# A change to a kernel

A Trainium2 kernel in raw Bass. Each change is traced through the code before it is run; then its result is given, and at the end why.

## The inputs

From the reference program:

~~~python
D_MODEL = 1024
BATCH = 1
SEQ = 512
DEPTH = 2
N_EVEN = (DEPTH + 1) // 2
N_ODD = DEPTH // 2
MEM_LEN = 256
NORM_EPS = 1e-6
MLA_HEADS = 8
MLA_NOPE = 64
MLA_ROPE = 32
MLA_QK = MLA_NOPE + MLA_ROPE
MLA_V = 64
MLA_Q_RANK = 384
MLA_KV_RANK = 256
ROPE_BASE = 10000.0
Q_BLOCK = 128
RW_HEADS = 8
RW_HEAD = 64
RW_DIM = RW_HEADS * RW_HEAD
RW_DECAY_LORA = 64
RW_AAA_LORA = 64
RW_GATE_LORA = 128
RW_LN_EPS = 64e-5
MLA_IN = MLA_Q_RANK + MLA_KV_RANK + MLA_ROPE
RW_IN = 3 * RW_DIM + RW_DECAY_LORA + RW_AAA_LORA + RW_GATE_LORA
EVEN_IN = MLA_IN + RW_IN
EVEN_MIX = MLA_HEADS * MLA_V + RW_DIM
SSM_INNER = 2 * D_MODEL
SSM_HEAD = 64
SSM_HEADS = SSM_INNER // SSM_HEAD
SSM_GROUPS = 4
SSM_STATE = 128
SSM_CONV = 4
SSM_CHUNK = 256
SSM_CONV_DIM = SSM_INNER + 2 * SSM_GROUPS * SSM_STATE
ODD_IN = SSM_INNER + SSM_CONV_DIM + SSM_HEADS
X_HEADS = 4
X_HEAD = 128
X_DIM = X_HEADS * X_HEAD
FFN_HIDDEN = -((-8 * D_MODEL) // (3 * 256)) * 256
CHUNK = 64
HEAD_DIM = 64
H_SPARSE = 8
def setup_inputs(seed=0):
    out = dict(first_inputs(seed))
    for name, value in second_inputs(seed + 1).items():
        if name != "x":
            out[name + "_2"] = value
    return out
def setup_inputs(seed=0):
    import zlib
    import numpy as np
    out = dict(_drawn_inputs(seed))
    spreads = {}
    factors = {'mla_q_norm': 6.497,
     'mla_kv_norm': 4.877,
     'mla_q_hnorm': 6.539,
     'mla_k_hnorm': 7.034,
     'rw_a0': 2.773,
     'rw_ln_b': 4.328,
     'ssm_conv_b': 2.854,
     'xa_norm_x': 6.011,
     'xa_norm_mem': 4.43,
     'xa_q_hnorm': 6.008,
     'xa_k_hnorm': 6.376,
     'mod_b_2': 4.435,
     'norm1_g_2': 7.006,
     'norm2_g_2': 5.481,
     'forget_bias_2': 2.905,
     'conv_b_2': 8.0,
     'final_g_2': 2.729}
    for name, (base, spread) in spreads.items():
        noise = np.random.default_rng([zlib.crc32(name.encode()), seed]).standard_normal(out[name].shape)
        drawn = base * np.exp(spread * noise) if base else spread * noise
        out[name] = jnp.asarray(drawn.astype(out[name].dtype))
    for name, factor in factors.items():
        out[name] = (out[name] * factor).astype(out[name].dtype)
    return out
~~~

## The kernel

This version passes the check below. Parts that the changes do not touch are left out, as marked.

~~~python
from contextlib import ExitStack
import numpy as np
import concourse.bass as bass
from concourse import mybir
F32 = mybir.dt.float32
F32R = mybir.dt.float32r
I32 = mybir.dt.int32
ALU = mybir.AluOpType
ACT = mybir.ActivationFunctionType
AX = mybir.AxisListType.X
ds = bass.ds
P = 128
S = 512
ST = S // P
# ... lines 15 to 19 left out
MT = MEM // P
H_MLA, NOPE, ROPE, V_MLA = 8, 64, 32, 64
QK = NOPE + ROPE
Q_RANK, KV_RANK = 384, 256
RW = 512
# ... lines 25 to 30 left out
X_H, X_HD = 4, 128
FFN = 2816
FT = FFN // P
HD = 64
# ... lines 35 to 47 left out
class Job:
    def __init__(self, W, widths, col0=0, pair=0, tokens=0, parts=None):
        self.KT = W.shape[0] // P
        self.view = W.rearrange("(t p) n -> p t n", p=P)
        self.widths, self.tokens = list(widths), tokens
        self.parts = []
        at = col0
        for width in self.widths:
            if pair:
                self.parts.append([(0, at, width // 2), (width // 2, at + pair, width // 2)])
                at += width // 2
            else:
                self.parts.append([(0, at, width)])
                at += width
        if parts:
            self.parts = parts
    def tiles(self, c):
        return self.tokens or -(-self.widths[c] // P)
# ... lines 66 to 68 left out
class Link:
    def __init__(self, eng, sem):
        self.eng, self.sem, self.base, self.n = eng, sem, 0, 0
    def __call__(self, ins):
        self.mark(ins)
        self.wait()
    def mark(self, ins):
        self.n += 1
        ins.then_inc(self.sem, 1)
    def wait(self):
        self.eng.wait_ge(self.sem, self.base + self.n)
class K:
# ... lines 81 to 88 left out
        self.W = ctx.enter_context(nc.sbuf_tensor("work", [P, A_END - A_WORK], F32))
        assert nc.sbuf_base == work + 4 * (A_END - A_WORK)
        self.PS = ctx.enter_context(nc.psum_tensor("banks", [P, 8, 512], F32))
# ... lines 92 to 99 left out
        self.plan = []
# ... lines 101 to 145 left out
        self.plan = plan
# ... lines 147 to 156 left out
    def keep_busy(self, pe, bank, n):
        for _ in range(n):
            pe.matmul(self.PS[:, bank, 0:P], self.ident, self.ones, start=True, stop=True)
# ... lines 160 to 204 left out
class Stream:
    def __init__(self, k, jobs, halves_at, opening=(), beside=None, closing=(), idle_first=3, opened=0):
        self.idle_first, self.opened = idle_first, opened
# ... lines 208 to 217 left out
        first = jobs[0][0].slice0
# ... lines 219 to 328 left out
        link = Link(dve, self.step)
        self.walk(lambda s: None, lambda f, q, c: f.vector(dve, link, q, c), lambda f: f.rate,
                  self.beside.vector(dve, link, None, None) if self.beside else iter(()))
    def run(self):
        k = self.k
        with k.stage() as st:
            self.rounded, self.slice_done, self.tile_done, self.step = st.signals(4)
            parts = [*self.opening, *(finish for _job, finish, _hi, _lo in self.jobs), *self.closing]
# ... lines 337 to 363 left out
class Finish:
    flush, rate, after = None, 2, None
# ... lines 366 to 369 left out
    def ready(self, pe, c, t):
# ... lines 371 to 388 left out
    def __init__(self, dst, after=None, flush=None, side=None, beside=None):
        self.dst, self.after, self.flush, self.side, self.beside = dst, after, flush, side, beside
# ... lines 391 to 412 left out
    def __init__(self, T, src, hi, lo, after=None):
        self.T, self.src, self.hi, self.lo, self.after = T, src, hi, lo, after
# ... lines 415 to 433 left out
class Rms:
    def __init__(self, k, T, src, gain, halves, squares_at, n_squares, rows_at, tmp, n_tmp, dim, shift=None):
# ... lines 436 to 439 left out
        self.dim, self.tmp, self.n_tmp = dim, tmp, n_tmp
# ... lines 441 to 480 left out
        self.bank = bank
# ... lines 482 to 504 left out
    def rest(self, dve, t):
        dve.wait_ge(self.rounded, self.tiles(t + 1))
        src = self.tmp(t % self.n_tmp)
        if self.shift is None:
            ins = dve.tensor_tensor(self.lo(t), src, self.hi(t), ALU.subtract)
        else:
            ins = dve.scalar_tensor_tensor(out=self.lo(t), in0=src, scalar=self.shift(t), in1=self.hi(t), op0=ALU.add,
# ... lines 512 to 515 left out
        for _ in range(steps):
# ... lines 517 to 586 left out
class AddToX(Finish):
# ... lines 588 to 593 left out
        self.k, self.rms, self.gate, self.after, self.flush, self.rms_later = k, rms, gate, after, flush, rms_later
# ... lines 595 to 599 left out
    def first(self, c):
        return sum(self.job.tiles(i) for i in range(c))
# ... lines 602 to 639 left out
    def vector(self, dve, link, q, c):
        for j in range(self.job.tiles(c)):
            self.stream.await_tile(dve, q, j)
            x, bank = self.k.X[:, self.first(c) + j, :], self.stream.bank(q, j)
            if self.gate is None:
                ins = dve.tensor_tensor(x, bank, x, ALU.add)
            else:
                ins = dve.scalar_tensor_tensor(out=x, in0=bank, scalar=self.gate(self.first(c) + j), in1=x, op0=ALU.mult,
# ... lines 648 to 658 left out
class Rider:
    STEPS = DT + 3
    HALF = DT // 2
    def __init__(self, k, l, slot_at, sum_at):
        cc, bc = k.cols["c_2"], k.cols[f"mod_b_2{l}"]
        self.k, self.out, self.bias, self.x = k, k.mod[l], k.par[:, bc:bc + 48], k.par[:, cc:cc + DT]
        self.slot, self.sum = k.view(slot_at, DT, 512), k.view(sum_at, 512)
        self.W = k.dram["mod_w_2"][l].rearrange("(t p) n -> p t n", p=P)
# ... lines 667 to 681 left out
    def vector(self, dve, link, i, bank):
        for t in range(DT):
# ... lines 684 to 686 left out
            else:
# ... lines 688 to 690 left out
                ins = dve.scalar_tensor_tensor(out=self.sum, in0=self.slot[:, t, :], scalar=self.x[:, t:t + 1],
# ... lines 692 to 713 left out
class Gates(Finish):
    def __init__(self, G, forget, attend, index):
        self.index = index
        self.G, self.forget, self.attend = G, forget, attend
    def of(self, stream, job):
        super().of(stream, job)
        self.attend.gates = self
    def first(self, c):
        return sum(self.job.tiles(i) for i in range(c))
    def tensor(self, pe, c, t):
# ... lines 724 to 727 left out
        if (c, t) == (4, 1):
            self.attend.begin(pe)
    def scalar(self, act, q, c):
# ... lines 731 to 736 left out
        if c == 3:
            yield
            self.attend.begin_scalar(act)
# ... lines 740 to 742 left out
class Forget:
    LOW = 32
    def __init__(self, k, T, l, at, rows_at, pick_at):
        self.k, self.T, self.bias = k, T, k.bc[f"forget_bias{l}"].unsqueeze(1).to_broadcast([P, ST, 8])
# ... lines 747 to 749 left out
    def signals(self, st):
        self.step, self.ready, self.bent, self.summed, self.staged, self.turned, self.rounded, self.done = st.signals(8)
    def tensor(self, pe):
        pass
    def add_up(self, pe, bank):
        self.sum_bank = bank
        pe.wait_ge(self.ready, 3)
# ... lines 757 to 761 left out
    def scalar(self, act, q, c):
        act.wait_ge(self.ready, 1)
        act.activation(self.b, self.b, ACT.Exp).then_inc(self.bent, 1)
        act.wait_ge(self.ready, 2)
        act.activation(self.b, self.b, ACT.Ln).then_inc(self.bent, 1)
        yield
    def vector(self, dve, _link, q, c):
        self.link = link = Link(dve, self.step)
        link(dve.tensor_tensor(self.a, self.T[:, :, OFF_FF:OFF_FF + 8], self.bias, ALU.add))
        link(dve.tensor_scalar(self.b, self.a, -1.0, None, ALU.mult))
        dve.tensor_tensor(self.b, self.b, self.a, ALU.min).then_inc(self.ready, 1)
        dve.wait_ge(self.bent, 1)
        dve.tensor_scalar(self.b, self.b, 1.0, None, ALU.add).then_inc(self.ready, 1)
        dve.wait_ge(self.bent, 2)
        link(dve.tensor_scalar(self.a, self.a, 0.0, None, ALU.min))
        dve.tensor_tensor(self.a, self.a, self.b, ALU.subtract).then_inc(self.ready, 1)
        link.mark(dve.memset(self.sums, 0.0))
        dve.tensor_tensor(self.pick, self.k.ident[:, 0:8], self.k.ident[:, self.LOW:self.LOW + 8], ALU.add)
        yield
    def stage(self, dve):
        self.link.wait()
        dve.wait_ge(self.summed, 1)
        for first in (0, self.LOW):
# ... lines 785 to 800 left out
    def more(self, block):
        pass
# ... lines 803 to 805 left out
class Attend:
    opens = None
    QB, KB, SB, TB, OB = 2, 3, (6, 7), (0, 1), (4, 5)
    def __init__(self, k, heads, scale, work_at, hi, lo, dk, dv, key_tiles, ready, masked=False, idle_first=0):
        self.idle_first = idle_first
        self.k, self.heads, self.scale, self.hi, self.lo, self.ready = k, heads, scale, hi, lo, ready
        self.dk, self.dv, self.key_tiles, self.masked = dk, dv, key_tiles, masked
# ... lines 813 to 816 left out
        self.sm = [take(n) for _ in range(2)] if masked else None
# ... lines 818 to 825 left out
    def more(self, block):
        pass
    def begin_pool(self, pool):
        pass
# ... lines 830 to 841 left out
    def turn_q(self, pe, h):
        if h >= 1:
            pe.wait_ge(self.q_ready, h)
        for t in range(ST):
            m = pe.transpose(self.bank(self.QB)[0:self.dk, t * P:(t + 1) * P], self.heads[h].q[:, t, :], self.k.ident)
# ... lines 847 to 857 left out
    def await_scores_bank(self, pe, u):
        if u >= 2 and self.masked:
# ... lines 860 to 862 left out
    def scores(self, pe, u):
# ... lines 864 to 869 left out
        pe.matmul(self.bank(self.SB[u % 2])[:, 0:n], self.qT[h % 2][0:self.dk, t * P:(t + 1) * P],
# ... lines 871 to 879 left out
    def mix(self, pe, u):
# ... lines 881 to 885 left out
        for c in range(n):
            v = self.heads[h].v(c).unsqueeze(1).to_broadcast([P, self.per, self.dv])
# ... lines 888 to 892 left out
        for t in range(ST):
            m = pe.transpose(self.bank(self.KB)[:, t * P:(t + 1) * P], self.out_tiles[p % 2][:, t, :], self.k.ident)
        m.then_inc(self.o_turned, 1)
    def begin(self, pe):
        self.turn_q(pe, 0)
        self.turn_k(pe, 0)
    def first_scores(self, pe):
        self.scores(pe, 0)
        self.scores(pe, 1)
    def tensor(self, pe):
        self.k.keep_busy(pe, self.SB[0], self.idle_first)
        self.ready(pe)
        self.begin(pe)
        self.first_scores(pe)
        self.go_on(pe)
    def go_on(self, pe):
        H = len(self.heads)
        for u in range(self.units):
            h, t = divmod(u, ST)
            if t == 0 and h + 1 < H:
# ... lines 913 to 927 left out
        self.k.keep_busy(pe, self.TB[0], 6)
    def take_q(self, act, h):
# ... lines 930 to 932 left out
        act.activation(self.qT[h % 2][0:self.dk, :], self.bank(self.QB)[0:self.dk, :], ACT.Copy,
# ... lines 934 to 941 left out
    def exps(self, act, u):
# ... lines 943 to 946 left out
        src = self.sm[u % 2] if self.masked else self.bank(self.SB[u % 2])
# ... lines 948 to 982 left out
    def rest_q(self, dve, h):
        pass
    def rest_k(self, dve, h):
        pass
    def peak(self, dve, u):
# ... lines 988 to 991 left out
        scores = self.bank(self.SB[u % 2])[:, 0:n]
        if self.masked:
# ... lines 994 to 998 left out
    def invert(self, dve, link, u):
        dve.wait_ge(self.exped, u + 1)
        link.mark(dve.reciprocal(self.inv[:, u % 8:u % 8 + 1], self.total[:, u % 8:u % 8 + 1]))
    def out(self, dve, link, u):
# ... lines 1003 to 1007 left out
        link.wait()
# ... lines 1009 to 1015 left out
        link = Link(dve, self.step)
# ... lines 1017 to 1041 left out
class StackedHeads(Attend):
    ASIDE = 16
    def __init__(self, k, heads, scale, split_at, work_at, few_at, out_tiles, twice, hi, lo, aside):
        self.k, self.heads, self.scale, self.hi, self.lo, self.aside = k, heads, scale, hi, lo, aside
        self.dk = self.dv = HD
        self.key_tiles, self.masked, self.per = (lambda t: t + 1), True, 2
# ... lines 1048 to 1058 left out
    def twice(self, pool, dst, a):
        return pool.tensor_copy(dst.rearrange("p t (i d) -> p t i d", d=HD),
                                a.unsqueeze(2).to_broadcast([P, ST, 2, HD]))
# ... lines 1062 to 1107 left out
        bank, q = self.bank(self.SB[u % 2])[:, 0:n], slice(t * P, (t + 1) * P)
# ... lines 1109 to 1122 left out
    def take_q(self, act, h):
# ... lines 1124 to 1126 left out
        act.activation(self.qs[h % 2], self.bank(self.QB), ACT.Copy, scale=-self.scale).then_inc(self.q_rounded, 1)
# ... lines 1128 to 1147 left out
    def __init__(self, k, hid_hi, hid_lo, sg_at, rider, rider0, after=None, flush=None):
        self.k, self.hi, self.lo, self.after, self.flush = k, hid_hi, hid_lo, after, flush
# ... lines 1150 to 1202 left out
class Convolved(Finish):
    def __init__(self, k, l, tile0, hid_hi, hid_lo, cv_at, sg_at, after=None, flush=None):
        self.k, self.l, self.tile0, self.hi, self.lo, self.after, self.flush = k, l, tile0, hid_hi, hid_lo, after, flush
# ... lines 1206 to 1242 left out
    def vector(self, dve, link, q, c):
# ... lines 1244 to 1248 left out
        link.wait()
# ... lines 1250 to 1258 left out
        link.wait()
# ... lines 1260 to 1266 left out
class Mixed(Finish):
    def __init__(self, k, xbc, sg_at, after=None, flush=None, tile0=0, before=None):
        self.tile0, self.before = tile0, before
        self.k, self.xbc, self.sg, self.after, self.flush = k, xbc, k.view(sg_at, 4, S), after, flush
# ... lines 1271 to 1286 left out
        for _ in range(6):
# ... lines 1288 to 1297 left out
    def vector(self, dve, link, q, c):
        for lag in range(1, 4):
            for j in range(4):
# ... lines 1301 to 1305 left out
                ins = dve.scalar_tensor_tensor(out=v, in0=self.stream.bank(q, j)[:, 0:S - lag],
# ... lines 1307 to 1314 left out
            link.wait()
# ... lines 1316 to 1324 left out
    def __init__(self, k, y, sg_at, norms, after=None, flush=None):
        self.k, self.y, self.sg, self.norms, self.after, self.flush = k, y, k.view(sg_at, 4, S), norms, after, flush
# ... lines 1327 to 1364 left out
        for _ in range(self.rate * (self.SUM - 2)):
# ... lines 1366 to 1385 left out
    def __init__(self, G, after=None, flush=None):
        self.G, self.after, self.flush = G, after, flush
# ... lines 1388 to 1399 left out
    def __init__(self, G, first, hi, lo, after=None, flush=None):
        self.G, self.first, self.hi, self.lo, self.after, self.flush = G, first, hi, lo, after, flush
# ... lines 1402 to 1440 left out
def inverse_root(dve, link, v, r, t, done=None):
    link(dve.reciprocal(r, r))
    refine_root(dve, link, v, r, t, done)
def refine_root(dve, link, v, r, t, done=None):
    link(dve.scalar_tensor_tensor(out=t, in0=v, scalar=-0.5, in1=r, op0=ALU.mult, op1=ALU.mult))
    link(dve.tensor_tensor(t, t, r, ALU.mult))
    ins = dve.scalar_tensor_tensor(out=r, in0=t, scalar=1.5, in1=r, op0=ALU.add, op1=ALU.mult)
# ... lines 1448 to 1451 left out
def norm(k, src, T, group, dst, sq, n_sq, ones, dim, eps=EPS, width=S, gain=None, shift=None, r=None, eps_op=ALU.add):
# ... lines 1453 to 1457 left out
    with k.stage() as st:
# ... lines 1459 to 1463 left out
        def apply(dve, link, g):
            dve.wait_ge(root_ready, g + 1)
            inverse_root(dve, link, mean(g % 2), r(g % 2), r(2)[:, 0:width])
            for t in range(g * group, (g + 1) * group):
                if dst(t) is not src(t):
                    dve.wait_ge(sq_free, T if n_sq >= T else t + 1)
                if gain is None:
                    ins = dve.tensor_tensor(dst(t), src(t), r(g % 2), ALU.mult)
                else:
                    ins = dve.scalar_tensor_tensor(out=dst(t), in0=src(t), scalar=gain(t), in1=r(g % 2),
# ... lines 1474 to 1504 left out
def setup(k):
# ... lines 1506 to 1532 left out
    k.bc = {}
# ... lines 1534 to 1539 left out
        k.bc[name] = k.const(ap.shape[0])
# ... lines 1541 to 1544 left out
    k.cos = [k.const(ST, h) for h in HALF]
    k.sin = [k.const(ST, h) for h in HALF]
# ... lines 1547 to 1560 left out
    with k.stage() as st:
# ... lines 1562 to 1574 left out
        def _(sp):
# ... lines 1576 to 1580 left out
            for name, ap in bcast:
                sp.dma_start(k.bc[name], ap.partition_broadcast(P)).then_inc(small_in, 16)
# ... lines 1583 to 1588 left out
        def _(act):
# ... lines 1590 to 1595 left out
            for n in range(2):
                m = ST * HALF[n]
                act.wait_ge(ang_ready, 2 * n + 2)
                act.activation(k.sin[n].rearrange("p t h -> p (t h)"), red[n][:, 0:m], ACT.Sin).then_inc(sin_ready, 1)
                act.activation(k.cos[n].rearrange("p t h -> p (t h)"), turn[n][:, 0:m], ACT.Sin).then_inc(sin_ready, 1)
# ... lines 1601 to 1732 left out
def rotate(dve, link, v, first, half, cos, sin, tmp):
    shape = [P, ST, v.shape[2], half]
    n = ST * v.shape[2] * half
    x1, x2 = v[:, :, :, first:first + half], v[:, :, :, first + half:first + 2 * half]
    t = [tmp[:, i * n:(i + 1) * n].rearrange("p (t h d) -> p t h d", t=ST, d=half) for i in range(4)]
    for i, (x, table) in enumerate(((x1, cos), (x2, sin), (x2, cos), (x1, sin))):
        link.mark(dve.tensor_tensor(t[i], x, table.unsqueeze(2).to_broadcast(shape), ALU.mult))
        if i % 2:
            yield
    link.wait()
    link.mark(dve.tensor_tensor(x1, t[0], t[1], ALU.subtract))
    link.mark(dve.tensor_tensor(x2, t[2], t[3], ALU.add))
    yield
    link.wait()
# ... lines 1747 to 1770 left out
        self.tmp = k.view(at, 3, MEM)
# ... lines 1772 to 1776 left out
        for _ in range(self.idle):
# ... lines 1778 to 1783 left out
        for _ in range(self.idle):
# ... lines 1785 to 1800 left out
class HeadsNormed:
# ... lines 1802 to 1806 left out
        self.mean, self.tmp = tmp[:, tiles * H:2 * tiles * H], tmp[:, 0:tiles * H]
        self.dk, self.gain, self.shape = dk, gain, [P, tiles, H, dk]
# ... lines 1809 to 1811 left out
        for _ in range(5):
# ... lines 1813 to 1816 left out
    def vector(self, dve, link, c, taken):
# ... lines 1818 to 1828 left out
        dve.tensor_tensor(self.v, self.v, self.gain.unsqueeze(1).unsqueeze(1).to_broadcast(self.shape),
                          ALU.mult).then_inc(self.normed, 1)
        yield
class QueryRoots:
    def __init__(self, src, H, dk, rows, tmp, r):
# ... lines 1834 to 1837 left out
        self.sum, self.tmp = tmp[:, n:2 * n], tmp[:, 0:n]
        self.rest, self.shape = rows.rest_of_mean, [P, ST, H]
    def signals(self, st):
        self.summed, self.rooted = st.signals(2)
    def scalar(self, act, c):
        for _ in range(8):
            yield
        self.attend.begin_scalar(act)
# ... lines 1846 to 1849 left out
    def vector(self, dve, link, c, taken):
# ... lines 1851 to 1855 left out
        dve.tensor_tensor(sum_, self.rv, self.rest.unsqueeze(2).to_broadcast(self.shape), ALU.add).then_inc(self.summed, 1)
# ... lines 1857 to 1860 left out
        self.attend.peak(dve, 0)
        self.attend.peak(dve, 1)
        yield
class CrossAttend(Attend):
# ... lines 1865 to 1872 left out
    def uses(self, queries, keys, values, roots):
        self.take_queries, self.normed_keys, self.take_values, self.roots = queries, keys, values, roots
        roots.attend = self
# ... lines 1876 to 1892 left out
    def take_q(self, act, h):
# ... lines 1894 to 1896 left out
        act.activation(self.qT[h % 2][0:self.dk, :], self.bank(self.QB)[0:self.dk, :], ACT.Copy).then_inc(self.q_ready, 1)
# ... lines 1898 to 1900 left out
    def exps(self, act, u):
# ... lines 1902 to 1905 left out
        act.activation(self.prob[u % 2][:, 0:n], self.bank(self.SB[u % 2])[:, 0:n], ACT.Exp, bias=self.top[:, u % 8:u % 8 + 1],
                       scale=self.root(u), accum_out=self.total[:, u % 8:u % 8 + 1]).then_inc(self.exped, 1)
    def peak(self, dve, u):
# ... lines 1909 to 1912 left out
        dve.tensor_reduce(raw, self.bank(self.SB[u % 2])[:, 0:n], AX, ALU.max).then_inc(self.low, 1)
# ... lines 1914 to 1919 left out
def cross_attention(k, plan, l, name, out_halves, opening, squares_at, rows_at, spare_at, halves_at, mem_at, mem_halves_at,
# ... lines 1921 to 1929 left out
    tmp, r = k.view(squares_at, 4 * S), k.view(rows_at, 16)
    normed_k = HeadsNormed(kv[:, :, 0:512], X_H, X_HD, k.bc[f"xa_k_hnorm{l}"], k.bc[f"xa_q_hnorm{l}"], MT, tmp[:, 0:2 * S],
# ... lines 1932 to 1936 left out
    heads = [Head(q[:, :, n * X_HD:(n + 1) * X_HD], kv[:, :, n * X_HD:(n + 1) * X_HD],
                  lambda c, n=n: kv[:, c, 512 + n * X_HD:512 + (n + 1) * X_HD], None, n) for n in range(X_H)]
    attend = CrossAttend(k, heads, 1.0, attend_at, *o_halves, X_HD, X_HD, lambda t: MT, None)
    take_v = Take(lambda c, j: kv[:, j, 512:1024], beside=attend)
    attend.uses(take_q, normed_k, take_v, roots)
    attend.opens = Opened(k, plan[f"xo{l}"], HALVES_AT)
    Stream(k, [*ahead, (plan[name], AddToX(k, rms=rms, after=after or opening, rms_later=True),
                        *out_halves), (plan[f"xk{l}"], take_k, mem.hi, mem.lo),
               (plan[f"xq{l}"], take_q, *h), (plan[f"xv{l}"], take_v, mem.hi, mem.lo)], halves_at,
           opening=[opening], beside=mem, closing=[attend], idle_first=0 if l == 0 else 6).run()
# ... lines 1947 to 1951 left out
        dt, tmp, cum = odd_steps(k)
# ... lines 1953 to 1962 left out
HALVES_AT = A_WORK + 25472
# ... lines 1964 to 1976 left out
        tmp, n_tmp = (lambda i: spare[:, i, :]), 3
    else:
        tmp, n_tmp = (lambda i: dst[:, i, :]), DT
    return Rms(k, DT, lambda t: k.X[:, t, :], gain, halves, at, n_squares, at + n_squares * S, tmp, n_tmp, D, shift=shift)
def add_ffn(plan, name, up, down):
    for n, (c0, m) in enumerate(FFN_HALVES):
        plan[f"{name}_up{n}"] = Job(up, [512] * m, col0=c0 * 256, pair=FFN)
        plan[f"{name}_down{n}"] = Job(down[c0 * 256:(c0 + m) * 256, :], X_WIDTHS)
# ... lines 1985 to 2000 left out
            (plan[f"conv{l}_up1"], up1, *h), (plan[f"conv{l}_down1"], down1, *hid)]
def at_tile(n):
    return A_WORK + n * S
def add_even(k, plan, d):
    W, rw0 = d["ev_w_in"][0], Q_RANK + KV_RANK + ROPE
    plan["ev_c"] = Job(W, [512, KV_RANK], parts=[[(0, 0, Q_RANK), (Q_RANK, Q_RANK + KV_RANK, P)],
# ... lines 2007 to 2013 stand in the diff
    rms = x_norm(k, lambda t: col(k, "ev_norm", t), halves, at=at_tile(22), n_squares=n_squares)
    rms.rows = k.PS[:, 7, :]
    return rms
def even(k, plan):
    W = at_tile
    h = split_tiles(k, W(0), A_H)
# ... lines 2020 to 2026 left out
                 lambda i: q_tmp[:, i, :], 3, Q_RANK)
    kv_norm = Rms(k, 2, lambda t: c[:, 3 + t, :], lambda t: col(k, "mla_kv_norm", t),
                  (lambda t: hi(3 + t), lambda t: lo(3 + t)), W(31), 2, W(33), lambda i: kv_tmp[:, i, :], 2, KV_RANK)
    q, kk, v = k.view(W(22), ST, H_MLA * QK), k.view(W(28), ST, H_MLA * QK), k.view(W(34), ST, H_MLA * V_MLA)
    squares = k.view(W(46), ST, H_MLA * QK)
    memory = MemNorm(k, W(46), W(50), W(34))
# ... lines 2033 to 2039 stand in the diff
             for n in range(H_MLA)]
    def ready(pe):
# ... lines 2042 to 2048 stand in the diff
    prep = RwkvPrep(k, p)
    Stream(k, [(plan["ev_rv"], ShiftedBeside(k, p, [[0, 1, 2, 3], [8, 9, 10, 11]], prep), *h)], W(52), opening=[prep.first],
           beside=prep).run()
    places = [A_H + t * S for t in range(8)] + [W(n) for n in (4, 5, 6, 7, 20, *range(22, 26), *range(34, 38), 46, 47,
                                                              *range(49, 60))]
    y = prep.kk
    tiles = k.view(W(0), 34, S)
# ... lines 2056 to 2059 left out
    out = (lambda t: o_hi(t) if t < 4 else r_hi(t - 4)), (lambda t: o_lo(t) if t < 4 else r_lo(t - 4))
    cross_attention(k, plan, 0, "ev_out", out, RwkvOut(k, y, p[:, 8:12, :], prep.bonus, prep.g, r_hi, r_lo), W(46), W(32),
                    W(35), A_WORK + 26880, W(51), A_H, W(24))
class Latents(Finish):
    def __init__(self, k, c, rope, k_rope, after, q_norm, kv_norm, memory):
        self.k, self.c, self.rope, self.k_rope, self.after, self.memory = k, c, rope, k_rope, after, memory
# ... lines 2066 to 2075 left out
    def tensor(self, pe, c, t):
# ... lines 2077 to 2086 left out
        if c == 1 and t == 3:
            pe.wait_ge(self.rope_taken, 1)
            for i in range(ST):
                m = pe.transpose(self.k.PS[:, 7, i * ROPE:(i + 1) * ROPE], self.rope[:, i * P:(i + 1) * P],
                                 self.k.ident[0:ROPE, 0:ROPE])
# ... lines 2092 to 2098 left out
    def scalar(self, act, q, c):
        norm, first = (self.q_norm, 0) if c == 0 else (self.kv_norm, 3)
# ... lines 2101 to 2106 left out
        if c == 0:
            self.stream.await_tile(act, q, 3)
            act.activation(self.rope, self.stream.bank(q, 3)[0:ROPE, :], ACT.Copy).then_inc(self.rope_taken, 1)
# ... lines 2110 to 2115 left out
    def vector(self, dve, link, q, c):
        if c == 0:
            yield from self.q_norm.finish_vector(dve, link)
            dve.wait_ge(self.rope_turned, 1)
            dve.tensor_copy(self.k_rope.rearrange("p t d -> p (t d)"),
                            self.k.PS[:, 7, 0:ST * ROPE]).then_inc(self.rope_ready, 1)
# ... lines 2122 to 2124 left out
class Queries(Finish):
    def __init__(self, q, squares, latents, after):
        self.q, self.squares, self.latents, self.after = q, squares, latents, after
# ... lines 2128 to 2131 left out
    def tensor(self, pe, c, t):
        if c == 0 and t == 0:
            self.latents.sum_kv(pe)
        if c == 0 and t == 1:
            self.latents.spread_kv(pe)
# ... lines 2137 to 2145 left out
class KeysValues(Finish):
    def __init__(self, kk, v, squares, after):
        self.kk, self.squares, self.after = kk, squares, after
        self.heads = kk.rearrange("p t (h d) -> p t h d", d=QK)
        self.v = v.rearrange("p t (h d) -> p t h d", d=V_MLA)
# ... lines 2151 to 2154 left out
    def scalar(self, act, q, c):
        heads = slice(4 * c, 4 * c + 4)
        for t in range(ST):
            self.stream.await_tile(act, q, t)
            bank = self.stream.bank(q, t).rearrange("p (h d) -> p h d", d=NOPE + V_MLA)
            act.activation(self.heads[:, t, heads, 0:NOPE], bank[:, :, 0:NOPE], ACT.Copy)
            act.activation(self.v[:, t, heads, :], bank[:, :, NOPE:], ACT.Copy).then_inc(self.taken, 1)
            yield
        if c == 1:
            act.wait_ge(self.taken, 8)
            act.wait_ge(self.prep.rope_spread, 1)
# ... lines 2166 to 2171 left out
class MemNorm:
# ... lines 2173 to 2210 left out
        for _ in range(self.FIRST):
# ... lines 2212 to 2224 left out
    def vector(self, dve, link):
# ... lines 2226 to 2237 left out
        rows = k.PS[:, 6, MEM:2 * MEM].unsqueeze(1).to_broadcast([P, 2, MEM])
# ... lines 2239 to 2243 left out
class HeadPrep:
    IDLE = 20
    def __init__(self, k, q, kk, squares, memory, latents, queries, keys, tmp, small_at):
        self.memory = memory
        self.k, self.squares, self.latents, self.queries, self.keys, self.tmp = k, squares, latents, queries, keys, tmp
        keys.prep = self
        n = ST * H_MLA
        self.heads = [a.rearrange("p t (h d) -> p t h d", d=QK) for a in (q, kk)]
        small = k.view(small_at, 6, n)
        self.mean, self.root, self.t = small[:, 0:2, :], small[:, 2:4, :], small[:, 4, :]
    def signals(self, st):
        self.memory.signals(st)
        self.rope_spread, self.reduced, self.averaged, self.logged, self.rooted, self.normed = st.signals(6)
    def more(self, block):
        pass
    def scalar(self, act, q, c):
        yield from self.memory.scalar(act)
        for n in range(2):
            for _ in range(self.IDLE + 2 - self.memory.SCALAR_STEPS if n == 0 else 11):
                yield
            act.wait_ge(self.averaged, n + 1)
# ... lines 2265 to 2270 stand in the diff
        for _ in range(self.IDLE - self.memory.VECTOR_STEPS):
            yield
        for t in range(ST):
# ... lines 2274 to 2280 stand in the diff
                if n == 0:
                    dve.wait_ge(self.queries.squared, ST + t + 1)
                else:
                    dve.wait_ge(self.keys.squared, t + 1)
                dve.tensor_reduce(mean[:, t * H_MLA:(t + 1) * H_MLA],
                                  self.squares[:, t, :].rearrange("p (h d) -> p h d", d=QK), AX,
                                  ALU.add).then_inc(self.reduced, 1)
                if t % 2:
# ... lines 2289 to 2294 stand in the diff
                link.mark(dve.tensor_tensor(v[:, t], v[:, t], per_head[:, t, :].unsqueeze(2).to_broadcast(shape), ALU.mult))
# ... lines 2296 to 2308 stand in the diff
        self.k, self.p, self.tiles, self.bend = k, p, tiles, bend
    def signals(self, st):
        self.begun, self.shifted = st.signals(2)
    def first(self, c):
        return sum(len(tiles) for tiles in self.tiles[:c])
    def await_free(self, eng, c):
        eng.wait_ge(self.shifted, self.first(c + 1))
    def scalar(self, act, q, c):
        for j, t in enumerate(self.tiles[c]):
            self.stream.await_tile(act, q, j)
# ... lines 2319 to 2326 stand in the diff
    def vector(self, dve, link, q, c):
        for j, t in enumerate(self.tiles[c]):
            dve.wait_ge(self.begun, self.first(c) + j + 1)
            v = self.p[:, t, 1:S]
            dve.scalar_tensor_tensor(out=v, in0=self.stream.bank(q, j)[:, 0:S - 1], scalar=col(self.k, "rw_mu", t), in1=v,
                                     op0=ALU.mult, op1=ALU.add).then_inc(self.shifted, 1)
            yield
class ShiftedBeside(Shifted):
    def __init__(self, k, p, tiles, prep):
        super().__init__(k, p, tiles)
        self.prep = prep
        prep.shifted = self
# ... lines 2339 to 2342 left out
class RwkvPrep:
    E05 = float(np.exp(-0.5))
    BANKS = (5, 6, 7, 4)
    class First:
        def __init__(self, prep):
            self.prep = prep
        def signals(self, st):
            pass
        def more(self, block):
            pass
        def tensor(self, pe):
            pass
# ... lines 2355 to 2359 left out
        W = at_tile
        self.k, self.p, self.first = k, p, RwkvPrep.First(self)
# ... lines 2362 to 2372 left out
    def more(self, block):
        pass
    def row(self, a, t):
        return a[t * ROW:(t + 1) * ROW]
    def tensor(self, pe, c, t):
# ... lines 2378 to 2402 left out
        if c == 1 and t in (4, 5):
            self.shifted.await_free(pe, 0)
# ... lines 2405 to 2423 left out
    def scalar(self, act, q, c):
# ... lines 2425 to 2450 left out
        for n, t in enumerate((0, 3, 1, 2)):
# ... lines 2452 to 2463 left out
        for _ in range(2 * DT):
# ... lines 2465 to 2469 left out
    def vector(self, dve, link, _q, _c):
# ... lines 2471 to 2501 left out
        for t in range(RT):
            dve.wait_ge(self.placed, t + 1)
            link.mark(dve.tensor_tensor(self.a[:, t, :], self.a[:, t, :], self.kk[:, t, :], ALU.mult))
        yield
        link.wait()
# ... lines 2507 to 2512 left out
        self.shifted.await_free(dve, 0)
# ... lines 2514 to 2533 left out
class RwkvOut:
    def __init__(self, k, y, v, bonus, g, hi, lo):
        W = at_tile
# ... lines 2537 to 2576 left out
    def scalar(self, act, q, c):
# ... lines 2578 to 2585 left out
        for _ in range(6):
            yield
        for t in range(RT):
            act.wait_ge(self.ready, t + 1)
            act.activation(self.hi(t), self.y[:, t, :], ACT.Copy).then_inc(self.rounded, 1)
            yield
    def vector(self, dve, link, q, c):
# ... lines 2593 to 2613 left out
        for t in range(RT):
# ... lines 2615 to 2619 left out
            dve.tensor_tensor(y[:, t, :], y[:, t, :], self.g[:, t, :], ALU.mult).then_inc(self.ready, 1)
# ... lines 2621 to 2624 left out
def recurrence(k, ka, kb, kk, kr, kv, lam, y, places, both):
# ... lines 2626 to 2637 left out
    S0, W = take(NP, CH), take(NP, CH)
# ... lines 2639 to 2680 left out
    def masked(m):
        return m.unsqueeze(1).to_broadcast([P, NP, CH])
    with k.stage() as st:
# ... lines 2684 to 2687 left out
        def _(pe):
# ... lines 2689 to 2713 left out
            def shape(c, name):
# ... lines 2715 to 2860 left out
        def _(dve):
            order = []
            def shape(c, name, ins):
# ... lines 2864 to 2869 left out
            def wait(c, name):
                need(dve, c, made_list, made, name)
            def take_power(c, x):
                wait(c, f"A{x}")
                shape(c, f"A{x}", dve.tensor_tensor(A[x][0], bank(4 * x), masked(BELOW), ALU.mult))
            def take_transposed(c, x):
                wait(c, f"AB{x}")
# ... lines 2877 to 2880 left out
            def take_weights(c, x):
                wait(c, f"KK{x}")
                dve.tensor_tensor(KR[x], bank(4 * x + 2), masked(UPTO), ALU.mult)
                shape(c, f"KT{x}", dve.tensor_tensor(KT[x], bank(4 * x + 2, LAST), masked(ABOVE), ALU.mult))
            def copy_a(c, n, x):
                wait(c, f"A{n}.{x}")
                shape(c, f"A{n}.{x}", dve.tensor_copy(A[x][1 - n % 2], bank(4 * x)))
            def extend(c, n, x):
# ... lines 2889 to 2891 left out
                else:
                    wait(c, f"M{m}.{x}")
# ... lines 2894 to 2897 left out
            def take_u(c, x):
                wait(c, f"U{x}")
                shape(c, f"U{x}", dve.tensor_copy(U, bank(4 * x + 3)))
            def next_state(c, x):
                wait(c, f"DS{x}")
# ... lines 2903 to 2906 left out
            def out(c, x):
                at = c * 2 * CH + x * CH
                wait(c, f"Y{x}")
# ... lines 2910 to 2951 left out
    W = d["od_w_in"][0]
# ... lines 2953 to 2957 left out
class Steps(Finish):
    def __init__(self, k, dt, tmp, cum, spread, rest_at, rounded_at, after=None, flush=None):
        self.k, self.after, self.flush, self.spread_with = k, after, flush, spread
        self.dt, self.tmp, self.cum = (v[0:SSM_H, :] for v in (dt, tmp, cum))
# ... lines 2962 to 2972 left out
    def vector(self, dve, link, q, c):
        k, dt, tmp, cum = self.k, self.dt, self.tmp, self.cum
# ... lines 2975 to 2991 left out
        mask, parts, ident, picks = self.spread_with
# ... lines 2993 to 3017 left out
    W = at_tile
# ... lines 3019 to 3030 left out
def state_space(k):
    nc, PS = k.nc, k.PS
    W = at_tile
    HG, NH, PAIRS = SSM_H // GROUPS, SSM_H, SSM_H // 2
    xbc = k.view(W(0), XBC // P, S)
    dt, _, cum = odd_steps(k)
# ... lines 3037 to 3047 left out
    mask, parts, ident, picks = odd_spread(k)
# ... lines 3049 to 3053 left out
    with k.stage() as st:
# ... lines 3055 to 3093 left out
        def _(pe):
# ... lines 3095 to 3129 left out
            def mix(n):
# ... lines 3131 to 3134 left out
                pe.wait_ge(masked, n + 1)
# ... lines 3136 to 3158 left out
        def _(act):
            def aux(kind, g, c, n, i):
# ... lines 3161 to 3166 left out
                elif kind == "CB":
                    act.wait_ge(cb_made, i)
                    if g >= 2:
                        act.wait_ge(masked, (g - 1) * HG)
# ... lines 3171 to 3235 left out
        def _(dve):
# ... lines 3237 to 3256 left out
            def mask_head(n):
                dve.wait_ge(decayed, n + 1)
                dve.wait_ge(cb_taken, n // HG + 1)
                dve.tensor_tensor(dec[n % 4], dec[n % 4], cb[n // HG % 2], ALU.mult).then_inc(masked, 1)
# ... lines 3261 to 3292 left out
            dve.tensor_tensor(since.rearrange("p (t n) -> p t n", n=P), cum[0:SSM_H, P:S].rearrange("p (t n) -> p t n", n=P),
                              starts.to_broadcast([SSM_H, 3, P]), ALU.subtract).then_inc(prepared, 1)
# ... lines 3295 to 3333 left out
def gains(dve, link, k, l):
    parts = []
# ... lines 3336 to 3340 left out
    link.wait()
# ... lines 3342 to 3356 left out
        for first, heads in self.DONE.get(c, ()):
# ... lines 3358 to 3364 left out
def second(k, plan, l, out):
# ... lines 3366 to 3377 left out
    heads = [Head(cols(n * HD), cols(OFF_KA), lambda t: cols(OFF_VA)[:, t, :], lambda t: keep[:, t, 0:(t + 1) * P], 0)
             for n in range(8)]
# ... lines 3380 to 3385 left out
    attend = StackedHeads(k, heads, HD ** -0.5, [*index_rows[0:3], spare[0], index_rows[3], spare[1]], HALVES_AT, few_at,
# ... lines 3387 to 3405 left out
class IndexScores:
# ... lines 3407 to 3418 left out
        self.doubled, self.turned, self.k_up, self.q_up, self.scored, self.bent, self.added, self.ready = st.signals(8)
# ... lines 3420 to 3424 left out
        first = sum(self.PASSES[:t])
# ... lines 3426 to 3473 left out
    def begin(self, dve):
# ... lines 3475 to 3478 left out
        dve.tensor_scalar(wi, wi, self.HEADS ** -0.5, None, ALU.mult).then_inc(self.ready, 1)
    def vector(self, dve, link, q, c):
        dve.wait_ge(self.turned, 1)
        dve.tensor_copy(self.kT, self.bank(3)).then_inc(self.k_up, 1)
        dve.memset(self.score, 0.0).then_inc(self.ready, 1)
        dve.wait_ge(self.ready, 2)
# ... lines 3485 to 3510 left out
class TopKeys:
# ... lines 3512 to 3522 left out
    def vector(self, dve, link, q, c):
# ... lines 3524 to 3526 left out
        for _ in range(TOPK // 8):
            link.wait()
# ... lines 3529 to 3531 left out
            link.wait()
# ... lines 3533 to 3536 left out
        link.wait()
# ... lines 3538 to 3543 left out
        d, plan = dram, {}
# ... lines 3545 to 3610 left out
~~~

## The check

Each version is built for the chip and then run in the instruction-level simulator with its race detector on. The run must end, and the outputs must be finite and agree with the reference within bounds. A version can fail by a data race, a semaphore race, a deadlock, NaN or inf, wrong values, a read of memory that it has not written, or a refusal by the build. The simulator fills memory that was never written with NaN and refuses most reads of bytes that still belong to an earlier tile.

## Change 1, to the kernel above

~~~diff
--- before.py
+++ after.py
@@ -2007,7 +2007,7 @@
                                                  [(0, Q_RANK, KV_RANK)]])
     plan["uq"] = Job(d["mla_w_uq"][0], [384] * 2, tokens=ST)
     plan["ukv"] = Job(d["mla_w_ukv"][0], [512] * 2, tokens=ST)
-    plan["ev_kw"] = Job(W, [512, 256], parts=[[(0, rw0 + RW, RW)], [(0, rw0 + 3 * RW, 256)]])
+    plan["ev_kw"] = Job(W, [256, 512], parts=[[(0, rw0 + 3 * RW, 256)], [(0, rw0 + RW, RW)]])
     plan["ev_rv"] = Job(W, [512] * 2, parts=[[(0, rw0, RW)], [(0, rw0 + 2 * RW, RW)]])
     plan["ev_out"] = Job(d["ev_w_out"][0], X_WIDTHS)
 def norm_even(k, halves, n_squares=4):
@@ -2033,7 +2033,7 @@
     latents = Latents(k, c, k.view(W(43), S)[0:ROPE, :], k.view(W(44), ST, ROPE), rms, q_norm, kv_norm, memory)
     queries = Queries(q, squares, latents, q_norm)
     keys = KeysValues(kk, v, squares, kv_norm)
-    shifted = Shifted(k, p, [[4, 5, 6, 7], [12, 13]], bend=True)
+    shifted = Shifted(k, p, [[12, 13], [4, 5, 6, 7]], bend=True)
     prep = HeadPrep(k, q, kk, squares, memory, latents, queries, keys, k.view(W(38), 4 * S), W(44) + ST * ROPE)
     heads = [Head(q[:, :, n * QK:(n + 1) * QK], kk[:, :, n * QK:(n + 1) * QK],
                   lambda t, n=n: v[:, t, n * V_MLA:(n + 1) * V_MLA], lambda t: k.causal[:, S - (t + 1) * P:S], n)
@@ -2042,7 +2042,7 @@
         pe.wait_ge(prep.normed, 2)
         shifted.await_free(pe, 1)
     o_hi, o_lo = split_tiles(k, W(38), W(42), 4)
-    attend = Attend(k, heads, QK ** -0.5, W(48), o_hi, o_lo, QK, V_MLA, lambda t: t + 1, ready, masked=True, idle_first=44)
+    attend = Attend(k, heads, QK ** -0.5, W(48), o_hi, o_lo, QK, V_MLA, lambda t: t + 1, ready, masked=True, idle_first=14)
     Stream(k, [(plan["ev_c"], latents, *h), (plan["uq"], queries, q_norm.hi, q_norm.lo),
                (plan["ukv"], keys, kv_norm.hi, kv_norm.lo), (plan["ev_kw"], shifted, *h)], W(52),
            opening=[NormRest(rms)], beside=prep, closing=[attend], idle_first=0).run()
@@ -2265,6 +2265,19 @@
             act.activation(self.root[:, n, :], self.mean[:, n, :], ACT.Ln).then_inc(self.logged, 1)
             act.wait_ge(self.logged, n + 1)
             act.activation(self.root[:, n, :], self.root[:, n, :], ACT.Exp, scale=-0.5).then_inc(self.rooted, 1)
+    def turn_rope(self, dve, link):
+        k, rope = self.k, self.latents.k_rope
+        gains, queries = k.bc["mla_k_hnorm"], k.bc["mla_q_hnorm"]
+        dve.wait_ge(self.rope_spread, 1)
+        link.mark(dve.tensor_tensor(rope, rope, gains[:, NOPE:QK].unsqueeze(1).to_broadcast([P, ST, ROPE]), ALU.mult))
+        link(dve.tensor_tensor(queries[:, 0:NOPE], queries[:, 0:NOPE], gains[:, 0:NOPE], ALU.mult))
+        for _ in rotate(dve, link, rope.unsqueeze(2), 0, ROPE // 2, k.cos[0], k.sin[0], self.tmp):
+            pass
+    def lay_rope(self, dve, link):
+        for t in range(ST):
+            link.mark(dve.tensor_copy(self.heads[1][:, t, :, NOPE:QK],
+                                      self.latents.k_rope[:, t, :].unsqueeze(1).to_broadcast([P, H_MLA, ROPE])))
+        link.wait()
     def vector(self, dve, link, _q, _c):
         k, shape = self.k, [P, H_MLA, QK]
         yield from self.memory.vector(dve, link)
@@ -2274,7 +2287,8 @@
             ins = dve.tensor_copy(self.heads[1][:, t, :, NOPE:QK],
                                   self.latents.k_rope[:, t, :].unsqueeze(1).to_broadcast([P, H_MLA, ROPE]))
         ins.then_inc(self.rope_spread, 1)
-        for n, name in enumerate(("mla_q_hnorm", "mla_k_hnorm")):
+        self.turn_rope(dve, link)
+        for n in range(2):
             v, mean, root = self.heads[n], self.mean[:, n, :], self.root[:, n, :]
             per_head = root.rearrange("p (t h) -> p t h", h=H_MLA)
             for t in range(ST):
@@ -2289,6 +2303,8 @@
                     yield
             dve.wait_ge(self.reduced, ST * (n + 1))
             dve.tensor_scalar(mean, mean, 1.0 / QK, EPS, ALU.mult, ALU.add).then_inc(self.averaged, 1)
+            if n == 1:
+                self.lay_rope(dve, link)
             dve.wait_ge(self.rooted, n + 1)
             refine_root(dve, link, mean, root, self.t)
             for t in range(ST):
@@ -2296,13 +2312,15 @@
                 if t % 2:
                     yield
             link.wait()
-            for t in range(ST):
-                link.mark(dve.tensor_tensor(v[:, t], v[:, t], k.bc[name].unsqueeze(1).to_broadcast(shape), ALU.mult))
-                if t % 2:
+            if n == 0:
+                for t in range(ST):
+                    link.mark(dve.tensor_tensor(v[:, t], v[:, t], k.bc["mla_q_hnorm"].unsqueeze(1).to_broadcast(shape),
+                                                ALU.mult))
+                    if t % 2:
+                        yield
+                link.wait()
+                for _ in rotate(dve, link, v, NOPE, ROPE // 2, k.cos[0], k.sin[0], self.tmp):
                     yield
-            link.wait()
-            for _ in rotate(dve, link, v, NOPE, ROPE // 2, k.cos[0], k.sin[0], self.tmp):
-                yield
             dve.sem_inc(self.normed, 1)
 class Shifted(Finish):
     def __init__(self, k, p, tiles, bend=False):
@@ -2319,8 +2337,8 @@
             act.activation(self.p[:, t, :], self.stream.bank(q, j), ACT.Identity,
                            scale=self.k.mu_kept[:, t:t + 1]).then_inc(self.begun, 1)
             yield
-        if self.bend and c == 1:
-            act.wait_ge(self.shifted, self.first(2))
+        if self.bend and c == 0:
+            act.wait_ge(self.shifted, self.first(1))
             act.activation(self.p[0:64, 12, :], self.p[0:64, 12, :], ACT.Tanh)
             act.activation(self.p[:, 13, :], self.p[:, 13, :], ACT.Sigmoid)
             yield
~~~

### Trace

Step 1, the hunks in order.
- `plan["ev_kw"]`: widths go from `[512, 256]` to `[256, 512]`, and the parts are swapped.
- `shifted`: tile lists become `[[12, 13], [4, 5, 6, 7]]`.
- `attend`: `idle_first` goes from 44 to 14, which is PE filler on bank `SB[0]`.
- `turn_rope`, `lay_rope`: new DVE methods on `latents.k_rope`, `k.bc["mla_q_hnorm"]`, `self.tmp` and `self.heads[1]`, with `rope_spread` and `link`.
- `HeadPrep.vector`: calls `turn_rope`, loops `for n in range(2)`, and calls `lay_rope` at `n == 1`. Gain and rotation now run only for `n == 0`.
- `Shifted.scalar`: the bend moves from `c == 1` with `first(2)` to `c == 0` with `first(1)`.

Step 2, job against tiles. Chunk 0 is 256 columns from `rw0 + 3 * RW`, so `tiles(0)` is 2 and feeds p tiles 12 and 13. Chunk 1 is 512 columns from `rw0 + RW`, so `tiles(1)` is 4 and feeds p tiles 4 to 7. `first(0)=0`, `first(1)=2`, `first(2)=6`. DVE waits `begun` for 1, 2, then 3 to 6, and raises `shifted` to 6. The columns still reach the right tiles.

Step 3, the bend. At `c == 0` ACT waits `shifted >= first(1) = 2`, met when DVE has finished tiles 12 and 13 in place. Tanh and Sigmoid then rewrite those tiles, and chunk 1 touches only 4 to 7. Values hold. Could the earlier wait close a cycle? DVE might already sit at `wait_ge(self.rooted, 2)` while ACT's second Ln and Exp lie behind the bend. The interleaving of `beside` with the finishers is in `walk`, which is left out. The new methods contain no `yield` of their own, so the `beside` step index of that DVE wait is unchanged. Nothing printed shows the cycle, and this stays a small open risk.

Step 4, arithmetic of the folding. Previously k = rotate(gain_k * root * raw). Root is one number per token and head, so it commutes with rotation. Rotating `gains[:, NOPE:QK] * k_rope` first and multiplying by root later gives the same rope part. On the nope part, `queries[:, 0:NOPE]` takes the product of both gains, and q·k is unchanged. The rotation of q touches only columns from `NOPE`. The product stays correct to rounding.

Step 5, `turn_rope` shapes. `rope` is [128, 4, 32], and `rope.unsqueeze(2)` is [128, 4, 1, 32]. In `rotate`, n = 4*1*16 = 64, so `tmp` columns 0 to 255 are used. The table broadcasts to [128, 4, 1, 16]. All operands are fp32 SBUF on VectorE, starting at partition 0.

Does the in-place gain on `rope` overtake the four copies that read it? Only the last copy increments `rope_spread`, and the new wait is on that value. Those copies are earlier DVE instructions, and the Trainium skill describes VectorE's queue as strict FIFO. The skill also warns that a same-engine read after write needs a semaphore. `link(...)` waits for both gain products, and `rotate` waits before its subtract and again at its end. The generator is exhausted by `for _ in rotate(...)`, so that last wait is issued.

Step 6, `tmp` used earlier. W(38) to W(41) is now written soon after the spread. What else may live there (`c`, `q_tmp`, `kv_tmp`) is in lines 2020 to 2026, left out. On DVE, `q_norm.finish_vector` precedes the `k_rope` copy. The remaining lifetime cannot be settled from the printed lines.

Step 7, `lay_rope`. It overwrites the rope columns of `heads[1]` that ACT squared. Before it, the `n == 1` loop waits `keys.squared >= 1..4`, so all four tiles have been squared. `link.wait()` completes the copies before the multiply by `per_head`. A final `link.wait()` stands before `dve.sem_inc(self.normed, 1)`. The write after read is closed by the `keys.squared` wait.

Step 8, the filler and the last chunk's banks. `Attend.tensor` runs `self.k.keep_busy(pe, self.SB[0], self.idle_first)` and only then `self.ready(pe)`. `SB` is `(6, 7)`, so 14 matmuls with `start=True` write `PS[:, 6, 0:128]`. `keep_busy` is printed whole and contains no wait. The waits on `prep.normed` and on `shifted >= 6` come afterwards, inside `ready`.

Which banks does the last chunk hold? The stream has `ev_c` 2, `uq` 2, `ukv` 2 and `ev_kw` 2 chunks, so q runs from 0 to 7. `Stream.bank(q, j)` is left out. Chunks hold up to four tiles in eight banks, which fits banks 0-3 for even q and 4-7 for odd q.
- `rms.rows = k.PS[:, 7, :]` belongs to the opening, beside chunk 0, which fits even chunks in 0-3.
- The rope transpose writes bank 7 during chunk 1, which has only two tiles (4 and 5).
- `RwkvPrep` has `BANKS = (5, 6, 7, 4)` and waits on chunk 0 only at `c == 1`.

All three fit that reading, though none prints it.

Step 9, the consequence. Before the change, q = 7 had two tiles, in banks 4 and 5, so the filler's bank 6 was idle. Now q = 7 has four tiles: p tile 4 in bank 4, 5 in bank 5, 6 in bank 6 and 7 in bank 7. ACT reads `self.stream.bank(q, 2)` for `p[:, 6, :]` and increments `begun`. DVE then reads `self.stream.bank(q, j)[:, 0:S - 1]` and increments `shifted`.

PE goes from the last matmul of tile 7 to the filler with nothing printed between that waits for `begun` or `shifted`. The filler therefore overwrites columns 0 to 127 of bank 6, unordered against both reads. Going from 44 repeats to 14 leaves the first write where it was.

Does an earlier free-bank wait cover it? A wait before q = 7 can only concern the readers of q = 5, since q = 7's readers come later. The Trainium skill states that a TensorE write against a ScalarE or VectorE access of one bank and quadrant is a collision the chip does not arbitrate. A wait in the omitted lines before the closing tensor work would save it. However, `ready` itself calls `shifted.await_free(pe, 1)`, which suggests no such wait exists there.

Step 10, weighing. The rope and gain folding holds in value and in order, with `tmp` lifetime and the bend's placement unprovable from the printed lines. The strongest fault is the filler in bank 6, now a live bank of the last `ev_kw` chunk, issued ahead of the waits that would free it. The race detector should meet that before the wrong p tile 6 reaches an output. The forecast is a data race on PSUM bank 6, resting on the inferred bank map.

Verdict before the run: it fails with a data race (chance of passing: 23 in 100).

### Result

The version failed with a data race.

~~~text
PsumBankConflict: PSUM bank conflict (core 0): Activation READ(banks) and the earlier PE WRITE(banks) both use PSUM bank 6, partitions 0-31, and nothing orders them: the earlier instruction is PE instruction #584 and engine Activation is only synchronized with PE instructions through #574.
Prior Instruction I-1141 :  PE Matmult out=[dt.float32@banks_set+3072:[[4096, 128], [1, 128]]] in=[dt.float32@kept_set+16512:[[22144, 128], [1, 128]], dt.float32@kept_set+16384:[[22144, 128], [1, 128]]] start_tensor_calc=True stop_tensor_calc=True tile_size=(128, 128) tile_position=(0, 0) 
Current Instruction I-1951 : ACT Activation wait:S[stage1_signal2]>=27 out=[dt.float32@work_set+7168:[[31006, 128], [1, 512]]] in=[dt.float32@banks_set+3072:[[4096, 128], [1, 512]], 0, dt.float32@kept_set+22039:[[22144, 128], [1, 1]], 0] func=ActivationFunctionType.Identity  update:S[stage1_signal41]++1
~~~

## Trying a fix

Steps 8 and 9: PE #584 is the filler write to `SB[0]`, bank 6 (3072 = 6 * 512). Activation's read waits only for count 27, p tile 6. The filler needs a bank outside 4 to 7; `QB` = 2 is likely idle and keeps it ahead of `ready`.

~~~diff
--- before.py
+++ after.py
@@ -901,5 +901,5 @@
         self.scores(pe, 1)
     def tensor(self, pe):
-        self.k.keep_busy(pe, self.SB[0], self.idle_first)
+        self.k.keep_busy(pe, self.QB, self.idle_first)
         self.ready(pe)
         self.begin(pe)
~~~

Chunk q = 6 has two tiles, likely in banks 0 and 1, so the last readers of bank 2 are those of q = 4, which PE likely awaits before q = 6. `turn_q` reuses bank 2 later on the same engine. `ready` still guards banks 6 and 7 before the scores. The risks are an unseen user of bank 2, or a fault in `lay_rope` or the values that the conflict hid. A pass is likely. Chance of passing: 84 in 100.

The patched version passed the check.

The pass confirms that the filler on bank 2 clears the conflict and that no second fault was hidden behind it in the simulator; the patched version was not run on a chip. It cures the fault with no added wait, keeps the filler ahead of `ready`, and gives up nothing of the change. That bank 2 is free by then rested on left-out lines. `KB`, bank 3, looks like another candidate by the same map.

## Why change 1 failed

The rule that decides the case is on the PSUM page of the Trainium skill: a TensorE write against a ScalarE access of one bank and quadrant is a collision, not arbitrated. Before the change the last chunk had two tiles, so by the inferred map it did not use the filler's bank. After the change its third tile, p tile 6, lies there, and no wait holds the filler behind that tile's readers. A chip could be harmed as well, by the collision or by overwritten bank data that ScalarE then copies into `p` (not run).

The trace in hindsight. Steps 8 and 9 decided it and hold. One sentence in step 6 overstates: by step 5's count the early write takes only `tmp` columns 0 to 255, the first half of W(38), not W(38) to W(41). The bank map was inferred because `Stream.bank` is left out; the message supports it for this chunk. The missing wait, guessed from `ready`, is confirmed by "nothing orders them". Step 9's DVE read is not named in the message. The open doubts, `tmp` lifetime in step 6 and the earlier bend in step 3, rested on left-out lines; the patched version keeps both and passed, which settles them for the simulator only.

To carry over. When chunks of a PSUM-banked stream are reordered or resized, recount which banks the last chunk now holds, and check every unguarded write that follows it, filler matmuls included, against the engines still reading those banks.
